# A change to a kernel

A Trainium2 kernel in Tile. Each change is traced through the code before it is run; then its result is given, and at the end why.

## The inputs

From the reference program:

~~~python
D_MODEL = 2048
BATCH = 1
SEQ = 512
DEPTH = 1
DEC_BATCH = 8
DEC_SEQ = 8
PAST_LEN = 512
PAGE_SIZE = 128
RET_HEADS = 4
RET_DK = 256
RET_DV = 256
RET_WIDTH = RET_HEADS * RET_DV
RET_CHUNK = 128
NSA_HEADS = 16
NSA_KV = 4
NSA_REP = NSA_HEADS // NSA_KV
HEAD_DIM = 64
NSA_WIDTH = NSA_HEADS * HEAD_DIM
CMP_LEN = 32
CMP_STRIDE = 16
CMP_HIDDEN = 256
SEL_BLK = 64
SEL_TOPK = 16
WINDOW = 512
WIN_QBLK = 128
SEL_QBLK = 32
SCALE = HEAD_DIM ** -0.5
D_MIX = RET_WIDTH + NSA_WIDTH
SPLITS = (RET_HEADS * RET_DK, RET_HEADS * RET_DK, RET_WIDTH, RET_WIDTH, NSA_WIDTH, 6 * NSA_KV * HEAD_DIM, 3 * NSA_HEADS)
D_IN = sum(SPLITS)
D_FF = 5632
CONV_W = 3
EPS = 1e-6
kernel_name = 'retnet_nsa_hymba_convffn_step'
_drawn_inputs = setup_inputs
def setup_inputs(seed: int = 0) -> dict:
    key = jax.random.key(seed)
    ks = iter(jax.random.split(key, 32))
    def nrm(shape, scale):
        return jax.random.normal(next(ks), shape, jnp.float32) * scale
    n_pages = PAST_LEN // PAGE_SIZE
    n_used = DEC_BATCH * n_pages
    n_pool = n_used + max(1, n_used // 4)
    win_buf = min(WINDOW, PAST_LEN)
    L = DEPTH
    return {
        'x_prompt': nrm((BATCH, SEQ, D_MODEL), 1.0),
        'x_sample': nrm((DEC_BATCH, DEC_SEQ, D_MODEL), 1.0),
        'cache_kv': nrm((L, n_pool, PAGE_SIZE, 4, NSA_KV, HEAD_DIM), 1.0),
        'cache_win': nrm((L, DEC_BATCH, win_buf, 2, NSA_KV, HEAD_DIM), 1.0),
        'state_ret': nrm((L, DEC_BATCH, RET_HEADS, RET_DK, RET_DV), 0.5),
        'state_conv': nrm((L, DEC_BATCH, CONV_W - 1, 2 * D_FF), 1.0),
        'page_table': jax.random.permutation(next(ks), n_pool)[:n_used].reshape(DEC_BATCH, n_pages).astype(jnp.int32),
        'g_attn': 1.0 + nrm((L, D_MODEL), 0.1),
        'w_in': nrm((L, D_MODEL, D_IN), D_MODEL ** -0.5),
        'q_norm': 1.0 + nrm((L, HEAD_DIM), 0.1),
        'k_norm_cmp': 1.0 + nrm((L, HEAD_DIM), 0.1),
        'k_norm_slc': 1.0 + nrm((L, HEAD_DIM), 0.1),
        'k_norm_win': 1.0 + nrm((L, HEAD_DIM), 0.1),
        'cmp_pe': nrm((L, 2, CMP_LEN, HEAD_DIM), 0.5),
        'cmp_w1': nrm((L, 2, CMP_LEN, HEAD_DIM, CMP_HIDDEN), (CMP_LEN * HEAD_DIM) ** -0.5),
        'cmp_b1': nrm((L, 2, CMP_HIDDEN), 0.01),
        'cmp_w2': nrm((L, 2, CMP_HIDDEN, HEAD_DIM), CMP_HIDDEN ** -0.5),
        'cmp_b2': nrm((L, 2, HEAD_DIM), 0.01),
        'ret_gn': 1.0 + nrm((L, RET_HEADS, RET_DV), 0.1),
        'w_out': nrm((L, D_MIX, D_MODEL), D_MIX ** -0.5),
        'g_ffn': 1.0 + nrm((L, D_MODEL), 0.1),
        'w_up': nrm((L, D_MODEL, 2 * D_FF), D_MODEL ** -0.5),
        'conv_w': nrm((L, CONV_W, 2 * D_FF), CONV_W ** -0.5),
        'conv_b': nrm((L, 2 * D_FF), 0.01),
        'w_down': nrm((L, D_FF, D_MODEL), D_FF ** -0.5),
    }
def setup_inputs(seed=0):
    import zlib
    import numpy as np
    out = dict(_drawn_inputs(seed))
    spreads = {}
    factors = {'q_norm': 3.494, 'k_norm_cmp': 8.0, 'cmp_b1': 8.0, 'cmp_b2': 8.0, 'conv_b': 8.0}
    for name, (base, spread) in spreads.items():
        noise = np.random.default_rng([zlib.crc32(name.encode()), seed]).standard_normal(out[name].shape)
        drawn = base * np.exp(spread * noise) if base else spread * noise
        out[name] = __import__('jax').numpy.asarray(drawn.astype(out[name].dtype))
    for name, factor in factors.items():
        out[name] = (out[name] * factor).astype(out[name].dtype)
    return out
~~~

## The kernel

This version passes the check below. Parts that the changes do not touch are left out, as marked.

~~~python
from collections import deque
from contextlib import ExitStack
import numpy as np
import concourse.bass as bass
from concourse import mybir
from concourse.bass import ds
F32 = mybir.dt.float32
F32R = mybir.dt.float32r
I32 = mybir.dt.int32
AF = mybir.ActivationFunctionType
ALU = mybir.AluOpType
AX = mybir.AxisListType
PSUM = bass.MemoryType.PSUM
DRAM = bass.MemoryType.DRAM
NT = 576
NP = 512
HB = 288
D_FF = 5632
EPS = 1e-6
FW = 594
WAIT, NOW = object(), object()
# ... lines 22 to 25 left out
class Stream:
    def __init__(self, k, raw_bufs, ahead):
        self.k = k
        self.raws = {}
        self.raw_order = []
        self.raw_tiles = {}
        self.chunks = []
        self.loaded = 0
        self.prepped = self.split = 0
        self.late = None
        self.used = 0
        self.raw_bufs = raw_bufs
        self.ahead = ahead
        self.parts = {}
        self.last_use = {}
    def add(self, key, ap, shape, sub):
        if key not in self.raws:
            self.raws[key] = (ap, shape)
            self.raw_order.append(key)
# ... lines 45 to 51 stand in the diff
        self.k.nc.sync.dma_start(out=t, in_=ap)
        self.raw_tiles[key] = t
        self.loaded += 1
# ... lines 55 to 61 stand in the diff
        lo = self.k.wpool.tile([128, 4, w], F32R, name="wlo", tag="wlo", bufs=self.ahead)
        self.k.nc.scalar.activation(hi, src, AF.Copy)
        self._lo()
        self.late = (hi, lo, src)
        self.parts[self.prepped] = (hi, lo)
        self.prepped += 1
    def _lo(self):
        if self.late:
            hi, lo, src = self.late
            self.k.nc.vector.tensor_tensor(lo, src, hi.bitcast(F32), ALU.subtract)
            self.late = None
# ... lines 73 to 82 stand in the diff
        if j >= self.split:
            self._lo()
        return self.parts.pop(j)
    def prep_to(self, n):
        while self.prepped < min(len(self.chunks), n):
            self._prep()
class Clock:
    def __init__(self):
        self.at = {"pe": 0.0, "dve": 0.0, "act": 0.0, "pool": 0.0, "sync": 0.0}
        self.written, self.read = {}, {}
        self.last = 0.0
    def issue(self, eng, outs, ins, cost, dma=0.0):
# ... lines 95 to 101 left out
        self.at[eng] = t + cost
# ... lines 103 to 111 left out
class Engine:
    def __init__(self, eng, clock, name, cost):
        self._eng, self._clock, self._name, self._cost = eng, clock, name, cost
    def __getattr__(self, f):
# ... lines 116 to 119 left out
        def call(*a, **kw):
            dma = f == "dma_start"
            c = 0.0 if dma else self._cost(f, a, kw)
            outs = [kw["out"] if "out" in kw else a[0]] + [kw[n] for n in ("accum_out",) if n in kw]
# ... lines 124 to 164 left out
        self.gen, self.time, self.last, self.eng, self.done = gen, time, last, "pe", False
class Kern:
# ... lines 167 to 171 left out
        self.threads = []
        self.flags = set()
        self.free = {}
        self.slots = {}
        self.held = set()
    def spawn(self, gen, now=False, first=False):
        k = self.clock
        th = Thread(gen, k.last + 180, k.last)
        self.threads.insert(0, th) if first else self.threads.append(th)
        if now:
            self.step(th)
        return th
    def join(self, *ths):
        while not all(t.done for t in ths):
            yield WAIT
    def step(self, th):
        k = self.clock
        while True:
# ... lines 190 to 214 left out
            else:
                t = k.ready(d) if d != 0 else th.last
# ... lines 217 to 222 left out
    def pump(self):
        k = self.clock.at
        for _ in range(6):
            if max(k["dve"], k["act"]) - k["pe"] > self.backlog:
                return
            for th in list(self.threads):
                if self.runs(th) and self.step(th):
                    break
# ... lines 231 to 244 stand in the diff
            return True
        return False
    def give(self, what):
        self.free[what] += 1
    def act(self, out, in_, func=AF.Copy, **kw):
        return self.nc.scalar.activation(out, in_, func, **kw)
    def sub(self, out, a, b):
        return self.nc.vector.tensor_tensor(out, a, b, ALU.subtract)
    def split(self, hi, lo, src):
        self.act(hi, src)
        self.sub(lo, src, hi.bitcast(F32))
    def split_ps(self, hi, lo, src, p):
        self.held.add(p.tensor.name)
        return self.spawn(self._split(hi, lo, src, p), first=True)
    def split_sb(self, hi, lo, src):
        return self.spawn(self._split(hi, lo, src), first=True)
    def _split(self, hi, lo, src, p=None):
# ... lines 262 to 273 left out
    def tr(self, out, in_):
        k = in_.shape[0]
        self.nc.tensor.transpose(out, in_, self.ident[:k, :k])
    def z(self, name="z"):
        return self.zpool.tile([128, NT], F32, name=name, tag="z")
    def ps(self, tag, shape=(128, 512)):
        t = self.psum.tile(list(shape), F32, name=tag, tag=tag, bufs=PSB[tag])
        self.slots.setdefault(tag, deque(maxlen=PSB[tag])).append(t.tensor.name)
        return t
# ... lines 283 to 289 left out
    def want(self, tag, shape=(128, 512), hold=False):
        yield tag
        while self.slot_free(tag) + 180 > self.clock.at["pe"]:
            yield tag
        t = self.ps(tag, shape)
        if hold:
            self.held.add(t.tensor.name)
        return t
    def done(self, t):
        self.held.discard(t.tensor.name)
    def zp(self):
        free = self.slot_free("zp")
        t = self.ps("zp", (128, 1024))
        self.clock.read[t.tensor.name] = free
        return t
    @staticmethod
    def halves(ps):
        return ps.rearrange("p (a b) -> p a b", a=2)[:, :, :HB]
    @staticmethod
    def h2(t):
# ... lines 310 to 324 stand in the diff
                    last = q == nq - 1 and i == 3
                    for n, (w, x) in enumerate(((hi, ahi), (lo, ahi), (hi, alo))):
                        for h in range(2):
                            self.mm(o[:M, 512 * h:512 * h + HB], w[:, i, :M], x[:, HB * h:HB * h + HB],
                                    first and n == 0, last and n == 2)
                        if n < 2:
                            self.pump()
# ... lines 332 to 338 stand in the diff
        ids = []
        for h in range(len(kts) // 8):
            r = kts[8 * h] * 128
            ap = w[r:r + 1024, c0:c0 + M].rearrange("(k p) c -> p k c", p=128)
            for s in range(2):
                ids.append(self.st.add((key, c0, h), ap, (8, M), lambda t, s=s: t[:, 4 * s:4 * s + 4, :]))
        return ids
    def add_pair(self, w, kts, c0, c1, key):
        ids = ([], [])
        for h in range(len(kts) // 8):
            r = kts[8 * h] * 128
            for s in range(2):
                for n, c in enumerate((c0, c1)):
# ... lines 352 to 373 stand in the diff
        nc.vector.memset(self.half, 0.0)
        for h in range(2):
# ... lines 376 to 437 stand in the diff
        if scale is None:
            self.nc.vector.tensor_tensor(self.h2(z[:M]), self.halves(ps)[:M], r, ALU.mult)
        else:
            self.nc.vector.scalar_tensor_tensor(self.h2(z[:M]), self.halves(ps)[:M], scale, r,
                                                op0=ALU.mult, op1=ALU.mult)
        return z
    def gates_done(self, ps):
        nc = self.nc
# ... lines 446 to 448 left out
        self.gsc = self.dram("gsc", (48, 64))
        nc.gpsimd.dma_start(out=self.gsc, in_=z[:48, NP:NT])
        self.gt = self.ppool.tile([128, 4, 48], F32, name="gt")
        yield "pe", z
        p = yield from self.want("fa", hold=True)
# ... lines 454 to 458 left out
    def norms(self, sq, w, sel, n):
# ... lines 460 to 487 left out
        outs = []
# ... lines 489 to 515 left out
    def kv_done(self, kind, gp, ps):
# ... lines 517 to 570 left out
    def add_post(self, gen):
        self.spawn(gen, now=True, first=True)
    def compress(self):
        nc, a = self.nc, self.a
        kv = a["cache_kv"][0].rearrange("n (p t) k g d -> n p t k (g d)", t=2)
        with ExitStack() as es:
# ... lines 577 to 600 left out
            for c in range(2):
# ... lines 602 to 604 left out
                for q in range(5):
                    if q < 4:
                        raws.append(pool.tile([128, 4, 256], F32, name="w1r", tag="pc", bufs=2))
# ... lines 608 to 613 left out
                for ch in range(3):
# ... lines 615 to 622 left out
                    ths = []
                    for s in range(3):
# ... lines 625 to 631 left out
                        for gp in range(2):
# ... lines 633 to 641 left out
                            else:
                                xr = self.z("xr")
# ... lines 644 to 715 left out
    def put_mix(self, kt, c0, src, w):
        hi, lo = self.zr("mh"), self.zr("ml")
# ... lines 718 to 756 left out
    def att_group(self, pool, st, g, dc, blk):
# ... lines 758 to 760 left out
        def load(kind, n):
            ld = pool.tile([128, 512], F32, name="ld", tag="ld", bufs=2)
            if kind == "v":
                nc.sync.dma_start(out=ld[:, :256].rearrange("p (a b) -> p a b", a=4),
                                  in_=self.vs[n, gp].rearrange("p (a b) -> p a b", a=4)[:, :, hs])
            elif kind == "q":
                for s in range(2):
                    nc.sync.dma_start(out=ld[64 * s:64 * s + 64],
                                      in_=self.qs[2 * g + n // 2][64 * (n % 2):64 * (n % 2) + 64])
            else:
                for s in range(2):
                    nc.sync.dma_start(out=ld[64 * s:64 * s + 64], in_=self.ks[n, gp][hs])
            return ld
# ... lines 774 to 891 left out
        ths = []
# ... lines 893 to 906 left out
        self.spawn(self.att_values(pool, st, g, r, half, spans, P, m, ths), first=True)
# ... lines 908 to 922 left out
        self.act(m, m, scale=-1.0)
# ... lines 924 to 969 left out
            st["mix"] = pool.tile([128, 512], F32, name="mx", tag="mx", bufs=2)
# ... lines 971 to 989 left out
            pool = es.enter_context(self.tc.tile_pool(name="dec", bufs=1, side="right"))
            st = {}
            bias = pool.tile([128, 552 + 520], F32, name="bias")
# ... lines 993 to 1088 left out
        self.spawn(self.dec_values(pool, st, b, P, m, late, mr, gd, md), first=True)
    def dec_bias(self, P, p, bias, m, br, hf, w):
# ... lines 1091 to 1093 left out
        add = lambda c0, c1, col: self.nc.vector.tensor_tensor_reduce(
# ... lines 1095 to 1100 left out
    def dec_values(self, pool, st, b, P, m, late, mr, gd, md):
# ... lines 1102 to 1126 left out
        ths = [self.split_ps(pm[0], pm[1], p[:48, :128], p)]
# ... lines 1128 to 1130 left out
        for br in range(2):
# ... lines 1132 to 1135 left out
            c0 = (0, 560)[br]
# ... lines 1137 to 1169 left out
    def ret_done(self, kind, h, half, ps):
        nc = self.nc
        z = self.ev(ps, scale=0.0625 if kind == "k" else None)
        key = (kind, h)
        if half == 0:
            self.rd[key] = self.dram(f"r{kind}{h}", (128, 2 * NT))
        d = self.rd[key]
        if kind in "qk":
            if half == 0:
                self.rx1 = z
                return
            x1 = self.rx1
            yield 0
            t1, t2 = self.z("t1"), self.z("t2")
            tt = nc.vector.tensor_tensor
            tt(t1, x1, self.cos, ALU.mult)
            tt(t2, z, self.sin, ALU.mult)
            tt(t1, t1, t2, ALU.subtract)
            gt = nc.gpsimd.tensor_tensor
            gt(x1, x1, self.sin, ALU.mult)
            gt(z, z, self.cos, ALU.mult)
            gt(z, z, x1, ALU.add)
            nc.gpsimd.dma_start(out=d[:, :NT], in_=t1)
            nc.gpsimd.dma_start(out=d[:, NT:], in_=z)
        else:
            if kind == "g":
                self.act(z, z, AF.Silu)
            nc.gpsimd.dma_start(out=d[:, NT * half:NT * half + NT], in_=z)
        if half == 1:
            self.flags.add(f"r{kind}{h}")
        yield 0
# ... lines 1201 to 1222 left out
    def ret_head(self, pool, h, zeta, bm, xi, dmk, qx):
# ... lines 1224 to 1242 left out
        ths = [self.split_sb(k[0], k[1], kf)]
# ... lines 1244 to 1252 left out
        sm, ths = [], []
        yield "pe", q[1], k[1]
        for j in range(4):
# ... lines 1256 to 1260 left out
            sm.append([pool.tile([128, n], F32R, name=f"s{i}", tag=f"s{i}{j}") for i in range(2)])
# ... lines 1262 to 1312 left out
        of = pool.tile([128, 2, NT], F32, name="of", tag="ld", bufs=3)
# ... lines 1314 to 1362 left out
    def ret_gate(self, pool, h, of):
        while f"rg{h}" not in self.flags:
            yield WAIT
        rg = pool.tile([128, 2, NT], F32, name="rg", tag="ld", bufs=3)
# ... lines 1367 to 1390 left out
    def ret_samples(self, pool, h, S, load_state, kd, sd, vd, bm, qx, of, ths):
# ... lines 1392 to 1422 left out
        ss = pool.tile([64, 1], F32, name="ss", tag="ss")
# ... lines 1424 to 1426 left out
        self.act(ss, ss, AF.Sqrt, scale=1.0 / 256, bias=self.eps[:64])
        yield "dve", ss
        nc.vector.reciprocal(ss, ss)
        nc.vector.tensor_scalar(t, t, ss, None, op0=ALU.mult)
        yield "pe", t
        p = yield from self.want("fa", hold=True)
        for e in range(2):
            self.tr(p[:, 64 * e:64 * e + 64], t[:, 128 * e:128 * e + 128])
        yield "act", p
        self.act(of[:, :, NP:NT], p[:, :128].rearrange("p (e i) -> p e i", e=2))
        self.done(p)
        self.give("samples")
    def ret_state(self, h, b, S, p, load_state):
        sn = self.z("sn")[:, :512]
        yield "dve", p
        self.nc.vector.scalar_tensor_tensor(sn, S[b].rearrange("p a b -> p (a b)"), GAM[h] ** 8, p,
                                            op0=ALU.mult, op1=ALU.add)
        self.done(p)
        self.nc.gpsimd.dma_start(out=self.a["ret_sample"][0, b, h].rearrange("(k p) e -> p k e", p=128),
# ... lines 1446 to 1457 stand in the diff
        nc.vector.tensor_tensor(self.h2(h), self.halves(ps), self.h2(x), ALU.add)
        sq = self.z("sq")
        self.act(sq, h, AF.Square)
        if ot == 0:
# ... lines 1462 to 1470 stand in the diff
        self.acts[kt] = (hi, lo)
    def second_norm(self):
        r = yield from self.norms([self.ssq], NT, self.ones, 2048)
        self.nc.vector.tensor_copy(self.rstd[:, :NP], r[0])
        self.nc.vector.tensor_copy(self.rstd[:, NP:NT], r[1][:, 64:128])
        self.done(r[0])
        self.done(r[1])
    def ffn_consts(self):
        nc, a = self.nc, self.a
        pool = self.fpool
        self.cw = pool.tile([128, 4, 88], F32, name="cw")
# ... lines 1482 to 1491 left out
        src = a["state_conv"][0].rearrange("b r (f p) -> f (b r) p", p=128)
# ... lines 1493 to 1501 left out
        self.U = [[pool.tile([128, FW], F32, name=f"u{i}{s}") for s in range(2)] for i in range(2)]
        for i in range(2):
            for s in range(2):
                nc.gpsimd.memset(self.U[i][s][:, 0:2], 0.0)
        yield 0
    def conv(self, f, s, ps):
        nc = self.nc
        c = 44 * s + f
        U = self.U[f % 2][s]
        r = self.rstd
        tt = nc.vector.tensor_tensor
        d = U[:, NP + 2:FW].rearrange("p (b i) -> p b i", i=10)
        tt(U[:, 2:2 + HB], ps[:, :HB], r[:, :HB], ALU.mult)
        tt(U[:, 2 + HB:2 + NP], ps[:, 512:512 + NP - HB], r[:, HB:NP], ALU.mult)
        tt(d[:, :, 2:10], ps[:, 512 + NP - HB:512 + HB].rearrange("p (b t) -> p b t", b=8),
           r[:, NP:NT].rearrange("p (b t) -> p b t", b=8), ALU.mult)
        nc.gpsimd.tensor_copy(d[:, :, 0:2], self.prev[:, c].rearrange("p (b r) -> p b r", b=8))
        if f % 7 == 0:
# ... lines 1520 to 1555 stand in the diff
        nc.vector.tensor_tensor(h, self.halves(ps), h, ALU.add)
        if last:
            self.spawn(self.store_y(ot))
    def store_y(self, ot):
        nc, a = self.nc, self.a
        h = self.hT[:, ot]
        yt = self.fpool.tile([128, 4, 128], F32, name="yt", tag="yt", bufs=2)
        yd = self.fpool.tile([64, 128], F32, name="yd", tag="yd", bufs=2)
        p = yield from self.want("fa")
        for t in range(4):
            self.tr(p[:, 128 * t:128 * t + 128], h[:, 128 * t:128 * t + 128])
        self.act(yt, p.rearrange("p (a b) -> p a b", a=4))
        yield 0
        p = yield from self.want("f2")
        self.tr(p[:64, :128], h[:, NP:NT])
# ... lines 1571 to 1575 left out
    def run(self):
        tc, nc, a = self.tc, self.nc, self.a
        with ExitStack() as es:
# ... lines 1579 to 1586 left out
            self.acts = [None] * 16
            self.st = Stream(self, 2, 4)
            w_in, w_out, w_up, w_down = a["w_in"][0], a["w_out"][0], a["w_up"][0], a["w_down"][0]
            K16 = list(range(16))
            plan = []
            for kind in ("k_cmp", "v_cmp"):
                for gp in range(2):
                    plan.append(("kv", kind, gp, 5120 + 256 * KIND[kind] + 128 * gp))
            plan.append(("gates", None, None, 6656))
            for gp in range(2):
                for kind in ("k_slc", "k_win", "v_slc", "v_win"):
                    plan.append(("kv", kind, gp, 5120 + 256 * KIND[kind] + 128 * gp))
                for i in range(4):
                    plan.append(("q", 4 * gp + i, None, 4096 + 512 * gp + 128 * i))
            for h in range(4):
                for kind, c0 in (("q", 0), ("k", 1024), ("v", 2048)):
# ... lines 1603 to 1626 stand in the diff
            self.spool = pp
            self.cos = pp.tile([128, NT], F32, name="cos")
            self.sin = pp.tile([128, NT], F32, name="sin")
            nc.sync.dma_start(out=self.cos, in_=a["c_cos"])
            nc.sync.dma_start(out=self.sin, in_=a["c_sin"])
            self.qdec = pp.tile([128, 8, 64], F32, name="qdec")
            self.kdec = pp.tile([128, 2, 2, 64], F32, name="kdec")
            self.kcd = [pp.tile([128, 2, 8, 32], F32R, name=f"kcd{i}") for i in range(2)]
            self.kcp = pp.tile([128, 4, 32], F32, name="kcp")
            self.vcp = pp.tile([128, 4, 64], F32, name="vcp")
# ... lines 1637 to 1648 stand in the diff
                    self.add_post(self.gates_done(ps))
                elif p[0] == "q":
# ... lines 1651 to 1714 stand in the diff
        for ot in range(16):
            acts = [self.gs[4 * c + i] for i in range(4)]
            ps, = self.gemm([([downs[c][ot]], 128, [0, 1, 2, 3], acts)])
            self.down_done(ot, ps, c == 10)
        for i in range(4):
            self.gs.pop(4 * c + i)
    def add_down(self, w, c):
        ids = []
        for o2 in range(8):
            ap = w[512 * c:512 * c + 512, 256 * o2:256 * o2 + 256].rearrange("(k p) c -> p k c", p=128)
            for s in range(2):
                ids.append(self.st.add(("down", c, o2), ap, (4, 256), lambda t, s=s: t[:, :, 128 * s:128 * s + 128]))
        return ids
def constants():
    f = np.float32
    c = {"c_ident": np.eye(128, dtype=f)}
# ... lines 1731 to 1759 left out
    same = (i[:, None] // 8 == i[None] // 8) & (i[None] >= i[:, None])
# ... lines 1761 to 1781 left out
    for name, shape in _OUTS:
# ... lines 1783 to 1787 left out
~~~

## The check

Each version is built for the chip and then run in the instruction-level simulator with its race detector on. The run must end, and the outputs must be finite and agree with the reference within bounds. A version can fail by a data race, a semaphore race, a deadlock, NaN or inf, wrong values, a read of memory that it has not written, or a refusal by the build. The simulator fills memory that was never written with NaN and refuses most reads of bytes that still belong to an earlier tile. Tile gives a tile its slot at its first write; tiles of one tag take their slots in the order in which the code first writes them, while other ready work may be reordered; a deadlock over slots is found when the kernel is built.

## Change 1, to the kernel above

~~~diff
--- before.py
+++ after.py
@@ -45,7 +45,7 @@
         self.chunks.append((key, sub))
         self.last_use[key] = len(self.chunks) - 1
         return len(self.chunks) - 1
-    def _load(self):
+    def load(self):
         key = self.raw_order[self.loaded]
         ap, shape = self.raws[key]
         t = self.k.wpool.tile([128] + list(shape), F32, name="raw", tag="raw", bufs=self.raw_bufs)
@@ -55,7 +55,7 @@
     def _prep(self):
         key, sub = self.chunks[self.prepped]
         while key not in self.raw_tiles:
-            self._load()
+            self.load()
         src = sub(self.raw_tiles[key])
         w = src.shape[-1]
         hi = self.k.wpool.tile([128, 4, w], F32R, name="whi", tag="whi", bufs=self.ahead)
@@ -73,10 +73,7 @@
             self.split += 1
         done = sum(1 for q in self.raw_order[:self.loaded] if self.last_use[q] < self.split)
         while self.loaded < len(self.raw_order) and self.loaded - done < self.raw_bufs:
-            self._load()
-    def start(self):
-        while self.loaded < min(self.raw_bufs, len(self.raw_order)):
-            self._load()
+            self.load()
     def get(self, j):
         if j >= self.prepped:
             self.prep_to(j + 1)
@@ -231,14 +228,16 @@
             else:
                 return
     backlog = 5000.0
-    def drain(self):
+    def until(self, ok):
         idle = 0
-        while self.threads:
+        while not ok():
             th = min(self.threads, key=lambda t: t.time)
             self.clock.at["pe"] = max(self.clock.at["pe"], th.time)
             idle = 0 if self.step(th) else idle + 1
             if idle > 2000 * (len(self.threads) + 1):
                 raise RuntimeError("threads wait for what never comes")
+    def drain(self):
+        self.until(lambda: not self.threads)
     def take(self, what):
         if self.free[what] > 0:
             self.free[what] -= 1
@@ -310,15 +309,16 @@
         return t.rearrange("p (a b) -> p a b", a=2)
     def dram(self, name, shape):
         return self.dpool.tile(list(shape), F32, name=name)
-    def gemm(self, tiles, on_kt=None):
+    def gemm(self, tiles, on_kt=None, before=None, ahead=None):
         outs = [self.zp() for _ in tiles]
         nq = len(tiles[0][0])
         for q in range(nq):
             parts = [self.st.get(t[0][q]) for t in tiles]
             for i in range(4):
+                if before:
+                    before(tiles[0][2][4 * q + i])
                 for t, o, (hi, lo) in zip(tiles, outs, parts):
-                    kts = t[2]
-                    kt = kts[4 * q + i]
+                    kt = t[2][4 * q + i]
                     ahi, alo = self.acts[kt] if t[3] is None else t[3][kt]
                     M = t[1]
                     first = q == 0 and i == 0
@@ -332,7 +332,7 @@
                 if on_kt:
                     on_kt(tiles[0][2][4 * q + i])
                 if i == 3:
-                    self.st.prep_to(max(t[0][q] for t in tiles) + 1 + self.st.ahead)
+                    self.st.prep_to(max(t[0][q] for t in tiles) + 1 + (ahead or self.st.ahead))
                 self.pump()
         return outs
     def add_tile(self, w, kts, c0, M, key):
@@ -352,22 +352,26 @@
                     ap = w[r:r + 1024, c:c + 128].rearrange("(k p) c -> p k c", p=128)
                     ids[n].append(self.st.add((key, c, h), ap, (8, 128), lambda t, s=s: t[:, 4 * s:4 * s + 4, :]))
         return ids
-    def consts(self):
+    def consts(self, xp):
         nc, a, cp = self.nc, self.a, self.cpool
         self.ident = cp.tile([128, 128], F32, name="ident")
-        nc.scalar.dma_start(out=self.ident, in_=a["c_ident"])
-        rows = self.z("rows")[:82, :128]
+        nc.sync.dma_start(out=self.ident, in_=a["c_ident"])
         v = lambda n, p: a[n].rearrange("l (r c) -> (l r) c", c=p)
-        nc.scalar.dma_start(out=rows[0:16], in_=v("g_attn", 128))
-        nc.scalar.dma_start(out=rows[16:32], in_=v("g_ffn", 128))
-        nc.scalar.dma_start(out=rows[32:40], in_=a["ret_gn"].rearrange("l h (r c) -> (l h r) c", c=128))
-        nc.scalar.dma_start(out=rows[40:44], in_=a["cmp_b1"].rearrange("l c (r p) -> (l c r) p", p=128))
+        ga = xp.tile([16, 128], F32, name="ga")
+        nc.scalar.dma_start(out=ga, in_=v("g_attn", 128))
+        rows = self.rows = xp.tile([66, 128], F32, name="rows")
+        load = nc.gpsimd.dma_start
+        load(out=rows[0:16], in_=v("g_ffn", 128))
+        load(out=rows[16:24], in_=a["ret_gn"].rearrange("l h (r c) -> (l h r) c", c=128))
+        load(out=rows[24:28], in_=a["cmp_b1"].rearrange("l c (r p) -> (l c r) p", p=128))
         for i, n in enumerate(("q_norm", "k_norm_slc", "k_norm_win", "k_norm_cmp")):
             for s in range(2):
-                nc.scalar.dma_start(out=rows[44 + i:45 + i, 64 * s:64 * s + 64], in_=a[n])
+                load(out=rows[28 + i:29 + i, 64 * s:64 * s + 64], in_=a[n])
         for s in range(2):
-            nc.scalar.dma_start(out=rows[48:50, 64 * s:64 * s + 64], in_=a["cmp_b2"].rearrange("l c d -> (l c) d"))
-        nc.scalar.dma_start(out=rows[50:82], in_=a["cmp_pe"].rearrange("l c (k t) d -> (l c k) (t d)", t=2))
+            load(out=rows[32:34, 64 * s:64 * s + 64], in_=a["cmp_b2"].rearrange("l c d -> (l c) d"))
+        load(out=rows[34:66], in_=a["cmp_pe"].rearrange("l c (k t) d -> (l c k) (t d)", t=2))
+        self.page = cp.tile([1, 32], I32, name="page")
+        load(out=self.page, in_=a["page_table"].rearrange("b p -> (b p)").rearrange("(o n) -> o n", o=1))
         self.eps = cp.tile([128, 1], F32, name="eps")
         nc.vector.memset(self.eps, EPS)
         self.half = cp.tile([128, 2], F32, name="half")
@@ -376,62 +380,81 @@
             nc.vector.memset(self.half[64 * h:64 * h + 64, h:h + 1], 1.0)
         self.ones = cp.tile([128, 1], F32, name="ones")
         nc.vector.memset(self.ones, 1.0)
-        self.page = cp.tile([1, 32], I32, name="page")
-        nc.scalar.dma_start(out=self.page, in_=a["page_table"].rearrange("b p -> (b p)").rearrange("(o n) -> o n", o=1))
         self.vec = cp.tile([128, 82], F32, name="vec")
         p = self.ps("f2")
-        self.tr(p[:, :82], rows)
-        nc.vector.tensor_copy(self.vec, p[:, :82])
-        self.qg8 = cp.tile([128, 1], F32, name="qg8")
-        nc.vector.tensor_scalar(self.qg8, self.vec[:, 44:45], 0.125, None, op0=ALU.mult)
+        self.tr(p[:, :16], ga)
+        self.act(self.vec[:, :16], p[:, :16])
+    def more_consts(self):
+        p = self.ps("f2")
+        self.tr(p[:, :66], self.rows)
+        self.act(self.vec[:, 16:82], p[:, :66])
+        self.qg8 = self.cpool.tile([128, 1], F32, name="qg8")
+        self.nc.vector.tensor_scalar(self.qg8, self.vec[:, 44:45], 0.125, None, op0=ALU.mult)
     def root(self, out, in_, n):
         self.act(out, in_, AF.Sqrt, scale=1.0 / n, bias=self.eps[:in_.shape[0]])
         self.nc.vector.reciprocal(out, out)
-    def load_x(self):
+    def x_start(self, xp):
         nc, a = self.nc, self.a
-        self.rstd = self.cpool.tile([128, NT], F32, name="rstd")
-        with self.tc.tile_pool(name="xp", bufs=1, side="right") as xp:
-            xs = []
-            for t in range(5):
-                n = 128 if t < 4 else 64
-                x = xp.tile([128, 2048], F32, name=f"x{t}")
-                src = a["x_prompt"][0, 128 * t:128 * t + 128] if t < 4 else a["x_sample"].rearrange("b t d -> (b t) d")
-                nc.sync.dma_start(out=x[:n], in_=src)
-                xs.append(x)
-            self.st.start()
-            ss = xp.tile([128, 5], F32, name="ss")
-            junk = xp.tile([128, 2048], F32, name="junk")
-            for t in range(5):
-                n = 128 if t < 4 else 64
-                nc.vector.scalar_tensor_tensor(junk[:n], xs[t][:n], 1.0, xs[t][:n], op0=ALU.mult, op1=ALU.mult,
-                                               accum_out=ss[:n, t:t + 1])
-            self.xT = []
-            for kt in range(16):
-                p = self.zp()
-                for t in range(5):
-                    n = 128 if t < 4 else 64
-                    self.tr(p[:, 128 * t:128 * t + n], xs[t][:n, 128 * kt:128 * kt + 128])
-                hi = self.apool.tile([128, NT], F32R, name=f"ah{kt}", tag=f"ah{kt}")
-                lo = self.apool.tile([128, NT], F32R, name=f"al{kt}", tag=f"al{kt}")
-                g = self.vec[:, kt:kt + 1]
-                self.act(hi, p[:, :NT], scale=g)
-                nc.vector.scalar_tensor_tensor(lo, p[:, :NT], g, hi.bitcast(F32), op0=ALU.mult, op1=ALU.subtract)
-                self.acts[kt] = (hi, lo)
-                xt = self.z("xt")
-                if kt % 2:
-                    self.act(xt, p[:, :NT])
-                else:
-                    nc.vector.tensor_copy(xt, p[:, :NT])
-                d = self.dram(f"xT{kt}", (128, NT))
-                nc.gpsimd.dma_start(out=d, in_=xt)
-                self.xT.append(d)
-            self.root(ss[:, 0:4], ss[:, 0:4], 2048)
-            self.root(ss[:64, 4:5], ss[:64, 4:5], 2048)
-            p = self.zp()
-            for t in range(5):
-                n = 128 if t < 4 else 64
-                self.tr(p[:, 128 * t:128 * t + n], ss[:n, t:t + 1].to_broadcast([n, 128]))
-            nc.vector.tensor_copy(self.rstd, p[:, :NT])
+        self.xs, self.xT = [], []
+        for b in range(4):
+            c = slice(512 * b, 512 * b + 512)
+            x = xp.tile([128, 4, 512], F32, name=f"x{b}")
+            d = xp.tile([64, 512], F32, name=f"d{b}")
+            nc.sync.dma_start(out=x, in_=a["x_prompt"][0, :, c].rearrange("(t p) c -> p t c", p=128))
+            nc.sync.dma_start(out=d, in_=a["x_sample"].rearrange("b t d -> (b t) d")[:, c])
+            self.xs.append((x, d))
+            if b < 2:
+                self.st.load()
+        self.ss = xp.tile([128, 4, 4], F32, name="ss")
+        self.ssd = xp.tile([64, 4], F32, name="ssd")
+        self.junk = [xp.tile([128, 512], F32, name=f"junk{i}") for i in range(2)]
+    def x_tile(self, kt):
+        nc = self.nc
+        b, i = kt // 4, kt % 4
+        x, d = self.xs[b]
+        p = self.ps("fa")
+        for t in range(4):
+            self.tr(p[:, 128 * t:128 * t + 128], x[:, t, 128 * i:128 * i + 128])
+        if i == 0:
+            self.px = self.ps("f2")
+            for n in range(4):
+                self.tr(self.px[:, 64 * n:64 * n + 64], d[:, 128 * n:128 * n + 128])
+        pd = self.px[:, 64 * i:64 * i + 64]
+        hi = self.apool.tile([128, NT], F32R, name=f"ah{kt}", tag=f"ah{kt}")
+        lo = self.apool.tile([128, NT], F32R, name=f"al{kt}", tag=f"al{kt}")
+        xt = self.z("xt")
+        g = self.vec[:, kt:kt + 1]
+        for src, c in ((p, slice(0, NP)), (pd, slice(NP, NT))):
+            self.act(hi[:, c], src, scale=g)
+            nc.vector.scalar_tensor_tensor(lo[:, c], src, g, hi.bitcast(F32)[:, c], op0=ALU.mult, op1=ALU.subtract)
+            if kt % 2:
+                self.act(xt[:, c], src)
+            else:
+                nc.vector.tensor_copy(xt[:, c], src)
+        self.acts[kt] = (hi, lo)
+        dst = self.dram(f"xT{kt}", (128, NT))
+        nc.gpsimd.dma_start(out=dst, in_=xt)
+        self.xT.append(dst)
+        for t in ([i] if i < 3 else [3, 4]):
+            src, o = (x[:, t], self.ss[:, t, b:b + 1]) if t < 4 else (d, self.ssd[:, b:b + 1])
+            j = self.junk[t % 2][:src.shape[0]]
+            if t % 2:
+                self.act(j, src, AF.Square, accum_out=o)
+            else:
+                nc.vector.scalar_tensor_tensor(j, src, 1.0, src, op0=ALU.mult, op1=ALU.mult, accum_out=o)
+    def x_norm(self):
+        nc = self.nc
+        r = self.cpool.tile([128, 5], F32, name="xr")
+        nc.vector.tensor_reduce(out=r[:, 0:4], in_=self.ss, axis=AX.X, op=ALU.add)
+        nc.vector.tensor_reduce(out=r[:64, 4:5], in_=self.ssd, axis=AX.X, op=ALU.add)
+        self.root(r[:, 0:4], r[:, 0:4], 2048)
+        self.root(r[:64, 4:5], r[:64, 4:5], 2048)
+        p, pd = self.ps("fa"), self.ps("fa")
+        for t in range(4):
+            self.tr(p[:, 128 * t:128 * t + 128], r[:, t:t + 1].to_broadcast([128, 128]))
+        self.tr(pd[:, :64], r[:64, 4:5].to_broadcast([64, 128]))
+        nc.vector.tensor_copy(self.rstd[:, :NP], p)
+        nc.vector.tensor_copy(self.rstd[:, NP:], pd[:, :64])
     def ev(self, ps, M=128, scale=None):
         z = self.z()
         r = self.h2(self.rstd[:M])
@@ -1446,12 +1469,29 @@
                                  in_=sn.rearrange("p (k e) -> p k e", k=2))
         if b + 2 < 8:
             load_state(b + 2)
-    def load_mix(self, kt):
-        hi = self.apool.tile([128, NT], F32R, name=f"ah{kt}", tag=f"ah{kt}")
-        lo = self.apool.tile([128, NT], F32R, name=f"al{kt}", tag=f"al{kt}")
-        self.nc.sync.dma_start(out=hi.bitcast(F32), in_=self.mixh[kt])
-        self.nc.sync.dma_start(out=lo.bitcast(F32), in_=self.mixl[kt])
-        self.acts[kt] = (hi, lo)
+    def slot(self, k):
+        return [self.apool.tile([128, NT], F32R, name=f"a{n}{k}", tag=f"a{n}{k}") for n in "hl"]
+    def load_mix(self, kt, queue):
+        t = self.slot(kt)
+        for x, d in zip(t, (self.mixh[kt], self.mixl[kt])):
+            queue.dma_start(out=x.bitcast(F32), in_=d)
+        self.mixs[kt] = t
+    def load_heads(self):
+        for h in range(4):
+            while f"mix{h}" not in self.flags:
+                yield WAIT
+            for e in range(2):
+                self.load_mix(2 * h + e, self.nc.gpsimd)
+            yield NOW
+    def xload(self, ot):
+        if ot < 16:
+            x = self.z("xr")
+            self.nc.sync.dma_start(out=x, in_=self.xT[ot])
+            return x
+    def part_done(self, ot, ps, x):
+        h = self.z("hx")
+        self.nc.vector.tensor_tensor(self.h2(h), self.halves(ps), self.h2(x), ALU.add)
+        self.nc.gpsimd.dma_start(out=self.xT[ot], in_=h)
     def out_done(self, ot, ps, x):
         nc = self.nc
         h = self.hT[:, ot]
@@ -1462,9 +1502,8 @@
             nc.vector.tensor_copy(self.ssq, sq)
         else:
             nc.vector.tensor_tensor(self.ssq, self.ssq, sq, ALU.add)
-    def split_h(self, kt):
-        hi = self.apool.tile([128, NT], F32R, name=f"ah{kt}", tag=f"ah{kt}")
-        lo = self.apool.tile([128, NT], F32R, name=f"al{kt}", tag=f"al{kt}")
+    def split_h(self, kt, k):
+        hi, lo = self.slot(k)
         g = self.vec[:, 16 + kt:17 + kt]
         self.act(hi, self.hT[:, kt], scale=g)
         self.nc.vector.scalar_tensor_tensor(lo, self.hT[:, kt], g, hi.bitcast(F32), op0=ALU.mult, op1=ALU.subtract)
@@ -1520,36 +1559,51 @@
             self.cst[s] = self.fpool.tile([128, 18, 7], F32, name="cst", tag=f"cst{s}", bufs=1)
         tail = bass.AP(tensor=U.tensor, offset=U[:, NP:NP + 1].offset, ap=[U.ap[0], [10, 9], [1, 2]])
         nc.gpsimd.tensor_copy(self.cst[s][:, :, f % 7].rearrange("p (k r) -> p k r", r=2), tail)
-        C = self.fpool.tile([128, FW - 2], F32, name="C", tag=f"C{s}", bufs=1)
-        w = self.cw
-        self.act(C, U[:, 2:FW], AF.Identity, scale=w[:, 2, c:c + 1], bias=w[:, 3, c:c + 1])
-        for j in range(2):
-            nc.vector.scalar_tensor_tensor(C, U[:, j:j + FW - 2], w[:, j, c:c + 1], C, op0=ALU.mult, op1=ALU.add)
-        if s == 0:
-            self.act(C, C, AF.Silu)
-        return C
-    def tails(self, f, s):
-        nc, a = self.nc, self.a
-        n = f % 7 + 1
-        p = yield from self.want("f2")
-        self.tr(p[:126, :128], self.cst[s].rearrange("p k j -> p (k j)"))
-        t = self.fpool.tile([126, 128], F32, name="ct", tag="ct", bufs=2)
-        self.act(t, p[:126, :128])
-        f0 = (44 * s + f - n + 1) * 128
-        for k in range(18):
-            dst = a["conv_prompt"][0, 0, k] if k < 2 else a["conv_sample"][0, (k - 2) // 2, k % 2]
-            nc.sync.dma_start(out=dst[f0:f0 + 128 * n].rearrange("(j p) -> j p", p=128), in_=t[7 * k:7 * k + n])
-        yield 0
-    def gate_mul(self, f, A, B):
+    def gated(self, f):
         nc = self.nc
+        w, C = self.cw, []
+        for s in range(2):
+            U, c = self.U[f % 2][s], 44 * s + f
+            t = self.fpool.tile([128, FW - 2], F32, name="C", tag=f"C{s}", bufs=1)
+            yield "act", U
+            self.act(t, U[:, 2:FW], AF.Identity, scale=w[:, 2, c:c + 1], bias=w[:, 3, c:c + 1])
+            yield "dve", t
+            for j in range(2):
+                nc.vector.scalar_tensor_tensor(t, U[:, j:j + FW - 2], w[:, j, c:c + 1], t, op0=ALU.mult, op1=ALU.add)
+            if s == 0:
+                yield "act", t
+                self.act(t, t, AF.Silu)
+            C.append(t)
+        A, B = C
         g = self.z("g")
+        yield "dve", A, B
         nc.vector.tensor_tensor(g[:, :NP], A[:, :NP], B[:, :NP], ALU.mult)
         d = lambda t: bass.AP(tensor=t.tensor, offset=t[:, NP + 2:NP + 3].offset, ap=[t.ap[0], [10, 8], [1, 8]])
         nc.vector.tensor_tensor(g[:, NP:NT].rearrange("p (b t) -> p b t", b=8), d(A), d(B), ALU.mult)
         hi = self.fpool.tile([128, NT], F32R, name="gh", tag="gh", bufs=5)
         lo = self.fpool.tile([128, NT], F32R, name="gl", tag="gl", bufs=5)
-        self.split(hi, lo, g)
+        yield "act", g
+        self.act(hi, g)
+        yield "dve", hi
+        self.sub(lo, g, hi.bitcast(F32))
         self.gs[f] = (hi, lo)
+    def tails(self, f, s):
+        nc, a = self.nc, self.a
+        n = f % 7 + 1
+        yield self.cst[s]
+        p = yield from self.want("f2", hold=True)
+        self.tr(p[:126, :128], self.cst[s].rearrange("p k j -> p (k j)"))
+        t = self.fpool.tile([126, 128], F32, name="ct", tag="ct", bufs=2)
+        yield "act", p
+        self.act(t, p[:126, :128])
+        self.done(p)
+        d = self.dram(f"ct{f}{s}", (126, 128))
+        nc.gpsimd.dma_start(out=d, in_=t)
+        cols = slice((44 * s + f - n + 1) * 128, (44 * s + f + 1) * 128)
+        d = d.rearrange("(k j) p -> k j p", j=7)[:, :n]
+        for rows, dst in ((slice(0, 2), a["conv_prompt"][0, 0]),
+                          (slice(2, 18), a["conv_sample"][0].rearrange("b r c -> (b r) c"))):
+            nc.gpsimd.dma_start(out=dst[:, cols].rearrange("k (j p) -> k j p", p=128), in_=d[rows])
     def down_done(self, ot, ps, last):
         nc = self.nc
         h = self.h2(self.hT[:, ot])
@@ -1603,24 +1657,33 @@
                     for half in range(2):
                         plan.append(("ret", kind, (h, half), c0 + 256 * h + 128 * half))
             rg = [("ret", "g", (h, half), 3072 + 256 * h + 128 * half) for h in range(4) for half in range(2)]
-            plan += rg[:6]
+            plan += rg
             jobs = [(p, self.add_tile(w_in, K16, p[3], 48 if p[0] == "gates" else 128, "in")) for p in plan]
-            last_in = (rg[6:], self.add_pair(w_in, K16, rg[6][3], rg[7][3], "in"))
-            KO = list(range(8, 16)) + list(range(8))
             n_up = 44
-            outs = [self.add_pair(w_out, KO, 0, 128, "out")]
-            outs += [self.add_tile(w_out, KO, 128 * o, 128, "out") for o in range(2, 14)]
-            outs.append(self.add_pair(w_out, KO, 14 * 128, 15 * 128, "out"))
-            KU = K16
+            outs = [[self.add_tile(w_out, list(range(k, k + 8)), 128 * o, 128, "out") for o in range(16)]
+                    for k in (8, 0)]
             ups, downs = [], []
             for f in range(44):
-                ups.append([self.add_tile(w_up, KU, c, 128, "up") for c in (128 * f, D_FF + 128 * f)])
+                ups.append([self.add_tile(w_up, K16, c, 128, "up") for c in (128 * f, D_FF + 128 * f)])
                 if f % 4 == 0 and f:
                     downs.append(self.add_down(w_down, f // 4 - 1))
             downs.append(self.add_down(w_down, 10))
-            self.consts()
-            self.load_x()
-            self.st.prep_to(4)
+            self.rstd = self.cpool.tile([128, NT], F32, name="rstd")
+            with tc.tile_pool(name="xp", bufs=1, side="right") as xp:
+                self.consts(xp)
+                self.x_start(xp)
+                self.x_tile(0)
+                self.st.prep_to(1)
+                self.x_tile(1)
+                def before(kt):
+                    if kt + 2 < 16:
+                        self.x_tile(kt + 2)
+                    if kt % 4 == 1:
+                        self.st.prep_to(kt // 4 + 2)
+                p, ids = jobs.pop(0)
+                ps, = self.gemm([(ids, 128, K16, None)], before=before, ahead=1)
+                self.x_norm()
+                self.more_consts()
             mid = es.enter_context(ExitStack())
             self.ppool = mid.enter_context(tc.tile_pool(name="nsa", bufs=1, side="right"))
             pp = self.ppool
@@ -1637,12 +1700,16 @@
             self.qs, self.ks, self.vs, self.vdec, self.xcs, self.rd = {}, {}, {}, {}, {}, {}
             self.mixh = [self.dram(f"mixh{k}", (128, NT)) for k in range(16)]
             self.mixl = [self.dram(f"mixl{k}", (128, NT)) for k in range(16)]
-            for b in range(8):
-                nc.gpsimd.dma_start(out=a["win_sample"].rearrange("l b t k g d -> (l b) t (k g d)")[b, 0:504],
-                                    in_=a["cache_win"][0, b, 8:512].rearrange("t k g d -> t (k g d)"))
+            self.add_post(self.kv_done(p[1], p[2], ps))
             self.spawn(self.background())
-            for p, ids in jobs:
-                ps, = self.gemm([(ids, 48 if p[0] == "gates" else 128, K16, None)])
+            self.mixs = {}
+            for n, (p, ids) in enumerate(jobs):
+                last = n == len(jobs) - 1
+                if last:
+                    self.until(lambda: "dec" in self.flags)
+                    self.spawn(self.load_heads())
+                ps, = self.gemm([(ids, 48 if p[0] == "gates" else 128, K16, None)],
+                                on_kt=(lambda kt: kt < 8 or self.load_mix(kt, nc.sync)) if last else None)
                 if p[0] == "kv":
                     self.add_post(self.kv_done(p[1], p[2], ps))
                 elif p[0] == "gates":
@@ -1651,64 +1718,64 @@
                     self.add_post(self.q_done(p[1], ps))
                 else:
                     self.add_post(self.ret_done(p[1], *p[2], ps))
-            ps = self.gemm([(ids, 128, K16, None) for ids in last_in[1]])
-            for p, o in zip(last_in[0], ps):
-                self.add_post(self.ret_done(p[1], *p[2], o))
-            self.drain()
             if self.stop == "mix":
+                self.drain()
                 for k in range(16):
                     for n, d in (("mixh", self.mixh), ("mixl", self.mixl)):
                         nc.sync.dma_start(out=self.dbg[n][k], in_=d[k])
                 return
+            x = [self.xload(0), self.xload(1)]
+            for ot in range(16):
+                ps, = self.gemm([(outs[0][ot], 128, list(range(8, 16)), self.mixs)])
+                self.part_done(ot, ps, x.pop(0))
+                x.append(self.xload(ot + 2))
+            self.drain()
             mid.close()
-            for kt in KO:
-                self.load_mix(kt)
-            self.finish(es, outs, ups, downs, KO)
+            self.finish(es, outs[1], ups, downs)
     def background(self):
         yield from self.compress()
         yield from self.attend()
         yield from self.decode()
         yield from self.retention()
-    def finish(self, es, outs, ups, downs, KO):
+    def finish(self, es, outs, ups, downs):
         tc, nc, a = self.tc, self.nc, self.a
         self.fpool = es.enter_context(tc.tile_pool(name="ffn", bufs=1, side="right"))
         self.hT = self.fpool.tile([128, 16, NT], F32, name="hT")
-        self.ssq = self.z("ssq")
+        self.ssq = self.fpool.tile([128, NT], F32, name="ssq", tag="C0", bufs=1)
         self.spawn(self.ffn_consts())
         self.cst = [None, None]
-        def xload(ot):
-            x = self.z("xr")
-            nc.sync.dma_start(out=x, in_=self.xT[ot])
-            return x
-        x0, x1 = xload(0), xload(1)
-        ps = self.gemm([(ids, 128, KO, None) for ids in outs[0]])
-        self.out_done(0, ps[0], x0)
-        self.out_done(1, ps[1], x1)
-        for ot in range(2, 14):
-            x = xload(ot)
-            ps, = self.gemm([(outs[ot - 1], 128, KO, None)])
-            self.out_done(ot, ps, x)
-        self.drain()
-        x0, x1 = xload(14), xload(15)
-        ps = self.gemm([(ids, 128, KO, None) for ids in outs[13]])
-        for kt in range(14):
-            self.split_h(kt)
-        self.out_done(14, ps[0], x0)
-        self.out_done(15, ps[1], x1)
-        self.split_h(14)
-        self.split_h(15)
-        self.spawn(self.second_norm())
+        x = [self.xload(0), self.xload(1)]
+        K16 = list(range(16))
+        for ot in range(16):
+            free = (lambda kt: kt < 7 and self.split_h(kt + 8, kt)) if ot == 15 else None
+            ps, = self.gemm([(outs[ot], 128, K16[:8], self.mixs)], on_kt=free)
+            self.out_done(ot, ps, x.pop(0))
+            x.append(self.xload(ot + 2))
+            if ot < 8:
+                self.split_h(ot, ot + 8)
+        self.split_h(15, 7)
+        norm = self.spawn(self.second_norm(), first=True)
         self.gs = {}
-        self.drain()
-        K16 = list(range(16))
+        win = a["win_sample"].rearrange("l b t k g d -> (l b) t (k g d)")
+        rest, ths = None, []
         for f in range(44):
-            C = [self.conv(f, s, self.gemm([(ups[f][s], 128, K16, None)])[0]) for s in range(2)]
-            self.gate_mul(f, *C)
+            for s in range(2):
+                ps, = self.gemm([(ups[f][s], 128, K16, None)])
+                if f == 0 and s == 0:
+                    self.until(lambda: norm.done and not self.threads)
+                self.conv(f, s, ps)
+            self.until(lambda: rest is None or rest.done)
+            rest = self.spawn(self.gated(f), first=True)
             if f % 7 == 6 or f == 43:
                 for s in range(2):
                     self.spawn(self.tails(f, s))
+            if 2 <= f < 18:
+                b, t = (f - 2) // 2, 252 * (f % 2)
+                nc.gpsimd.dma_start(out=win[b, t:t + 252],
+                                    in_=a["cache_win"][0, b, 8 + t:260 + t].rearrange("t k g d -> t (k g d)"))
             if f % 4 == 0 and f:
                 self.down(f // 4 - 1, downs)
+        self.until(lambda: rest.done)
         self.down(10, downs)
         self.drain()
     def down(self, c, downs):
~~~

### Trace

1. The hunks, in order.
 - `_load` becomes `load` and `start` goes; tag `raw`, `bufs=self.raw_bufs`.
 - `drain` is built on `until(ok)`.
 - `gemm` gains `before` and `ahead`; `add_tile` is unchanged.
 - `consts(xp)`: `ga` [16,128] and `rows` [66,128] in pool `xp`, on the scalar and gpsimd queues; `more_consts` fills `vec[:, 16:82]`.
 - `load_x` becomes `x_start`, `x_tile`, `x_norm`: PSUM tags `fa` and `f2`, tiles `x{b}`, `d{b}`, `ss`, `ssd`, `junk`.
 - `slot`, `load_mix`, `load_heads`, `part_done`, `split_h(kt, k)`: tags `ah*`, `al*`.
 - `gated` is now a generator; `tails` goes through DRAM tile `ct{f}{s}`.
 - Plan: all eight `rg` are single jobs; `outs` is two lists of 16 tiles, one for k=8 and one for k=0.
 - `run` interleaves x work with the first gemm and runs the first half of the out projection before `mid.close()`; `finish` runs the second half and spreads the `win_sample` copies.

2. Are the constants in the right columns? `rows[0:16]` goes to vec 16:32, `rows[16:24]` to 32:40, 24:28 to 40:44, 28:32 to 44:48, 32:34 to 48:50, 34:66 to 50:82. These are the old positions. `vec[:, :16]` comes from `ga`. The counts 16+8+4+4+2+32 = 66 fill the tile, so no row of it is unwritten.

3. Is the x statistic complete? For each block b, i=0,1,2 squares t=i, and i=3 squares t=3 and t=4. Over four blocks `ss[:, t, b]` has all 16 entries and `ssd[:, b]` all 4. The reduce over X sums b. `r[64:128, 4]` is never written, but the only reads of column 4 are `r[:64, 4:5]`. Closed.

4. Does `px` survive its four uses? It is written at i=0 and read for i=0..3. The next `f2` tile comes at the next i=0, after those reads are issued, and no thread has been spawned yet. `x_tile(kt+2)` runs in `before(kt)`, so `self.acts[kt]` exists when the matmuls of kt read it: tiles 0 and 1 precede the gemm and tile 15 comes at kt=13.

5. First gemm and chunk stream. `prep_to(1)` prepares chunk 0. At kt=1 `prep_to(2)`, at kt=5 `prep_to(3)`, at kt=9 `prep_to(4)`, at kt=13 `prep_to(5)`. Chunks 1, 2 and 3 are ready before their `get`. Chunk 4 is the fifth `whi` tile over 4 slots and needs chunk 0's slot, whose matmuls (kt 0..3) were issued long before. No cycle.

6. Are the stream keys unique after the plan change? `add_tile` does `for h in range(len(kts) // 8)` and calls `self.st.add((key, c0, h), ap, ...)`. For the input tiles kts has 16 entries, so h=0,1 names the two row halves. For the new out tiles kts is `list(range(k, k + 8))`, 8 entries, so h is 0 only. For k=8, o=0 the key is `("out", 0, 0)` with r=1024. For k=0, o=0 the key is again `("out", 0, 0)` with r=0. `add` holds `if key not in self.raws:`, so the second ap is dropped. All 16 raws of the k=0 half collide; rows 0..1023 of `w_out` are never loaded.

7. What does the stream then do? `self.chunks.append((key, sub))` still adds 32 chunks for `outs[1]`, and `self.last_use[key] = len(self.chunks) - 1` moves the last use of every out raw into that second half. At `outs[1][0]`, `_prep` finds `("out", 0, 0)` in `raw_tiles`, since no printed line removes an entry, and takes `src = sub(self.raw_tiles[key])`: the tile loaded for `outs[0][0]`. If that ran, it would be the wrong weights.

8. Can that tile still be live? Tag `raw` has `raw_bufs` = 2 from `Stream(self, 2, 4)`. Number the out raws R0..R15. R0 and R1 take the two slots once the input raws are released. In `_lo`, `done` counts only raws with `last_use < split`, so no out raw counts while the chunks of the first half are prepared and the look-ahead stops. `_prep` for o=2 still finds its key missing and `while key not in self.raw_tiles: self.load()` writes R2. R2 needs the slot of R0 or R1.

9. When is R0 released? A tile's release depends on all of its accessors. R0's accessors include the `activation(hi, src, AF.Copy)` and the subtraction for the chunks of `outs[1][0]`. R1's include those of `outs[1][1]`. So the R2 load waits for one of those late reads.

10. Can those late reads run first? They write `whi` and `wlo` tiles, tags with 4 slots, first written in code order. Between them and R2 stand the `whi` tiles of o=2..15, 14 × 2 = 28 chunks. The first of these copies from R2. The late `whi` therefore comes after a `whi` that needs R2, and R2 needs the late read. This is a cycle: R2 load, release of R0, late copy, its `whi` place, copy from R2. No schedule avoids it, as 16 raws are held over 2 slots. Tile finds slot deadlocks when the kernel is built.

11. Does the old code show the contrast? There KO had 16 entries, so keys (c0, 0) and (c0, 1) were distinct, and each raw was last used by its own two chunks. The `up` keys still have h=0,1 over distinct columns, and the `down` keys carry c and o2. Only `out` collides.

12. Remaining places. `load_mix(kt)` for kt≥8 is issued after the last input gemm's matmuls of kt and after `"dec" in self.flags`. `load_heads` may issue a gpsimd load into `ah0` before the last gemm's matmuls have finished; it waits for readers that do not visibly need that load. In `finish`, `split_h(ot, ot + 8)` takes slots 8..15, whose mixes the first half has finished with. `split_h(kt + 8, kt)` for kt<7 follows the last matmuls of that kt, and slot 7 follows at the end. `part_done` writes `xT` on gpsimd and `xload` reads it on sync; both are tracked accesses of one DRAM tile.

13. `tails` now holds its `f2` tile until the copy is issued. Its DRAM tile `d[:, :n]` covers k rows 0..17, with rows 0:2 and 2:18 going to the two outputs. When n<7, the `cst` columns past n may carry older values, but they are not stored. Slot counts for tags `z` and `PSB` are left out.

14. Weighing. The key collision is certain. By data alone it would give wrong out-projection values, but the stale tiles must stay alive across 14 further loads on two slots, so the scheduler should meet the cycle before anything runs. The forecast is a slot deadlock found at build over tag `raw`, with wrong values or a refused stale read as lesser possibilities.

Verdict before the run: it deadlocks (chance of passing: 3 in 100).

### Result

The version deadlocked.

~~~text
DeadlockException: Deadlock detected!
Tile raw_15218 (needed by I-15219, InstDMACopy from kernel.py::127) is waiting for a slot of tag 'raw' (without tag= or offset=, a tile's tag is its name) of pool 'w' (bufs=2); all of that tag's slots are held by raw_14884, raw_15001.
If the tiles on a line above must be live at the same time, raise bufs= for their tag or give some of them another tag.
  line 1851, in kernel: with _tile.TileContext(nc) as tc:
~~~

## Trying a fix

Step 6 found the fault: `("out", c0, 0)` names both row halves. The message matches steps 8 to 10: `raw_15218` is likely R2, and `raw_14884` and `raw_15001`, holding both slots, likely R0 and R1. Keys need the row start; `add_pair` has the same slip.

~~~diff
--- before.py
+++ after.py
@@ -342,5 +342,5 @@
             ap = w[r:r + 1024, c0:c0 + M].rearrange("(k p) c -> p k c", p=128)
             for s in range(2):
-                ids.append(self.st.add((key, c0, h), ap, (8, M), lambda t, s=s: t[:, 4 * s:4 * s + 4, :]))
+                ids.append(self.st.add((key, c0, r), ap, (8, M), lambda t, s=s: t[:, 4 * s:4 * s + 4, :]))
         return ids
     def add_pair(self, w, kts, c0, c1, key):
@@ -351,5 +351,5 @@
                 for n, c in enumerate((c0, c1)):
                     ap = w[r:r + 1024, c:c + 128].rearrange("(k p) c -> p k c", p=128)
-                    ids[n].append(self.st.add((key, c, h), ap, (8, 128), lambda t, s=s: t[:, 4 * s:4 * s + 4, :]))
+                    ids[n].append(self.st.add((key, c, r), ap, (8, 128), lambda t, s=s: t[:, 4 * s:4 * s + 4, :]))
         return ids
     def consts(self, xp):
~~~

With the row start in the key, the two out halves have 16 raws each, with starts 1024 and 0, and each raw ends with its own two chunks, so two slots suffice. The input and `up` keys stay distinct. No tile or buffer is added. The remaining risk is a second fault hidden by the deadlock, such as slots of `z` or `ah0` while `load_heads` overlaps the last input product; a pass is likelier than not. Chance of passing: 77 in 100.

The patched version passed the check.

The run confirms the key repair; the patched version was not run on a chip. The patch cures the fault and gives up no part of the change. The edit in `add_pair`, which no printed line still calls, is not proven alone. The forecast's "No tile or buffer is added" is false of tiles: `self.raws[key] = (ap, shape)` now registers 16 more, each loaded into a `raw` tile. That the tiles named are R0, R1 and R2 remains likely.

## Why change 1 failed

The rule that decides the case is that a tag's slot frees only after the last access to its tile, while tiles of one tag are first written in code order; both come from the stated check and from Tile's tracking. Before the change each output column block was added with all 16 entries of `KO`, so h was 0 and 1 on different rows and no raw outlived its own two chunks. The new key also restores the dropped rows 0 to 1023 of `w_out`.

On a chip. The build stops while the instructions are being ordered, so no program exists and nothing reaches a chip.

The trace in hindsight. The forecast was right: the cycle over slots is met when the kernel is built, before wrong weights could appear. Step 6 decided it, by running `range(len(kts) // 8)` for eight entries; steps 7 to 10 carried the shared key to the slots, and their counts recompute. Steps 12 and 13 left open the `load_heads` order and the slot counts of `z` and `PSB`. The patched version passed with those lines as they stand, so none of them hid a second fault that the check finds. Two slips decided nothing. Step 1 lists `part_done` under the tags `ah*` and `al*`, but it takes its tile from `self.z("hx")`. Step 13 says that the `cst` columns past `n` are not stored, but `nc.gpsimd.dma_start(out=d, in_=t)` stores their rows in the DRAM tile, and only the copies to the outputs leave them out.

To carry over. When a change splits one tiled operand into several calls of a helper that caches loads by key, recompute the keys of each call and check that different source regions never share one. A shared key also stretches the first tile's life to the last call, which a pool of few slots may not allow.
